# A change to a kernel

A Trainium2 kernel in raw Bass. Each change is traced through the code before it is run; then its result is given, and at the end why.

## The inputs

From the reference program:

~~~python
D_MODEL = 1024
BATCH = 1
SEQ = 256
DEPTH = 1
N_META = 16
D_MIX = D_MODEL
D_HYENA = D_MIX // 2
D_HGRN = D_MIX - D_HYENA
HYENA_ORDER = 2
SHORT_CONV = 3
FILTER_EMB = 33
FILTER_BANDS = (FILTER_EMB - 1) // 2
FILTER_HIDDEN = 64
DECAY_TARGET = 1e-2
FAST_DECAY_PCT = 0.3
SLOW_DECAY_PCT = 1.5
HGRN_HEAD_DIM = 128
HGRN_HEADS = D_HGRN // HGRN_HEAD_DIM
CHUNK = 64
N_GROUPS = 8
EXPERTS_PER_GROUP = 8
N_EXPERTS = N_GROUPS * EXPERTS_PER_GROUP
TOP_K = 2
D_EXPERT = D_MODEL // 2
MOE_BLOCK = 128
D_HYENA_PROJ = (HYENA_ORDER + 1) * D_HYENA
D_HGRN_PROJ = 5 * D_HGRN
D_IN_PROJ = D_HYENA_PROJ + D_HGRN_PROJ
EPS = 1e-6
DEPTH_2 = 2
N_MEM = 256
N_BRANCH = 5
BRANCH_WIDTH = D_MODEL // 2
N_HEADS = 4
HEAD_DIM = BRANCH_WIDTH // N_HEADS
SB_BLOCK = 128
GMLP_BLOCK = 128
GM_GROUPS = 4
CONV_WIDTH = 4
ROPE_BASE = 10000.0
_first_inputs = second_inputs
_narrow_inputs = second_inputs
_drawn_inputs = setup_inputs
def setup_inputs(seed=0):
    out = dict(first_inputs(seed))
    for name, value in second_inputs(seed + 1).items():
        if name != "x":
            out[name + "_2"] = value
    return out
def setup_inputs(seed=0):
    import zlib
    import numpy as np
    out = dict(_drawn_inputs(seed))
    spreads = {}
    factors = {'lb_bwd': 4.615,
     'b_fgate_2': 26.088,
     'hgrn_norm': 3.975,
     'filt_freq': 3.375,
     'hyena_norm': 2.772,
     'norm_ffn': 3.011}
    for name, (base, spread) in spreads.items():
        noise = np.random.default_rng([zlib.crc32(name.encode()), seed]).standard_normal(out[name].shape)
        drawn = base * np.exp(spread * noise) if base else spread * noise
        out[name] = jnp.asarray(drawn.astype(out[name].dtype))
    for name, factor in factors.items():
        out[name] = (out[name] * factor).astype(out[name].dtype)
    return out
~~~

## The kernel

This version passes the check below. Parts that the changes do not touch are left out, as marked.

~~~python
import math
from contextlib import ExitStack
import numpy as np
import concourse.bass as bass
from concourse import mybir
F32 = mybir.dt.float32
I32 = mybir.dt.int32
ALU = mybir.AluOpType
ACT = mybir.ActivationFunctionType
AX = mybir.AxisListType.X
P = 128
D = 1024
KD = D // P
SEQ = 256
META = 16
T = META + SEQ
HALF = D // 2
HY = 3 * HALF // P
HG = 5 * HALF // P
CH = 64
PADT = (-META) % CH
TP = T + PADT
NCH = TP // CH
NF = T
TW = [P, P, T - 2 * P]
# ... lines 26 to 29 left out
FE = HALF
LAYERS = 2
NH, HD = 4, 128
# ... lines 33 to 36 left out
TWO_PI_HI = 6.28125
TWO_PI_LO = 2 * math.pi - 6.28125
BIG = 1e30
SCALE = HD ** -0.5
# ... lines 41 to 47 stand in the diff
ON_TOKENS = ("mem_v", "sb_v", "ml_v", "rt_v", "gm_v")
MERGE_ORDER = (4, 0, 1, 3, 2)
SHARED_W = 28300
class Pack:
    def __init__(self):
        self.parts, self.at, self.n = [], {}, 0
# ... lines 54 to 57 left out
        self.at[name] = (self.n, a.shape[1])
# ... lines 59 to 66 left out
def shape_constants():
    c = Pack()
    i = np.arange(P)
    c.add("ident", np.eye(P))
    c.add("ones", np.ones((P, P)))
# ... lines 72 to 152 left out
class Chain:
    def __init__(self, eng, sem):
        self.eng, self.sem, self.base, self.n = eng, sem, 0, 0
    def tick(self, ins):
        self.n += 1
        ins.then_inc(self.sem, 1)
    def link(self, ins):
        self.tick(ins)
        self.eng.wait_ge(self.sem, self.base + self.n)
    def turn(self, i, per, start):
        self.base, self.n = start + i * per, 0
    def end_turn(self, per):
        assert self.n == per, (self.sem, self.n)
class Layout:
    def __init__(self, arena, at=0):
        self.arena, self.at = arena, at
    def take(self, *dims):
        n = int(np.prod(dims))
        v = self.arena[:, self.at:self.at + n]
        self.at += n
        if len(dims) == 2:
            v = v.rearrange("p (a b) -> p a b", b=dims[1])
        elif len(dims) == 3:
            v = v.rearrange("p (a b c) -> p a b c", b=dims[1], c=dims[2])
        return v
def norm_squares(act, src, squares, done):
    act.activation(squares, src, ACT.Square).then_inc(done, 1)
def norm_sum(pe, ones, squares, n, out, done):
    for k in range(n):
        last = pe.matmul(out, ones, squares[:, k, :], start=(k == 0), stop=(k == n - 1))
    last.then_inc(done, 1)
def norm_rstd(act, chain, out, total, width, eps, done):
    chain.link(act.activation(out, total, ACT.Ln, bias=eps, scale=1.0 / width))
    act.activation(out, out, ACT.Exp, scale=-0.5).then_inc(done, 1)
def build_program(nc, d, spot, stop_after=None):
    with ExitStack() as ctx:
        named = {}
        def sem(name):
            if name not in named:
                named[name] = nc.alloc_semaphore(name)
            return named[name]
        ring = ctx.enter_context(nc.sbuf_tensor("ring", [P, RING, WSLOT], F32))
        arena = ctx.enter_context(nc.sbuf_tensor("arena", [P, SHARED_W], F32))
        rounds = ctx.enter_context(nc.sbuf_tensor("rounds", [P, 2], I32))
        pos_i = ctx.enter_context(nc.sbuf_tensor("pos_i", [P, SEQ], I32))
        ps = ctx.enter_context(nc.psum_tensor("ps", [P, 8, 512], F32))
# ... lines 199 to 205 left out
        rstd = lay.take(T)
# ... lines 207 to 210 left out
        def P1(name, i=None, rows=P):
            at, w = spot["first"][name]
            return param1[0:rows, at:at + w] if i is None else param1[0:rows, at + i:at + i + 1]
        ident, ones, eps = C("ident"), C("ones"), C("eps")
        m1 = Layout(arena, free_at)
        four = m1.take(4, 3, NF)
        cosm, sinm, icos, isin = (four[:, j] for j in range(4))
        conv = m1.take(HY, T)
        hg = m1.take(HG, TP)
        assert m1.at <= SHARED_W, m1.at
        scratch = ring[:, RING1:RING, :].rearrange("p a b -> p (a b)")
# ... lines 222 to 225 left out
        padded4 = padded.rearrange("p a b -> p (a b)")[:, 0:4 * T].rearrange("p (a b) -> p a b", b=T)
        assert m2.at <= 2 * WSLOT
        def xr(v):
            return v.rearrange("p a b -> p (a b)")
# ... lines 230 to 239 left out
        JOB_AT, STEP_OF, JOB_ENDS, at = {}, {}, [], 0
# ... lines 241 to 320 left out
        JEXP_AT = {"sb_z": (0, 1), "xa_z": (4, 1), "ml_z": (8, 1), "rt_z": (12, 1), "gm_z": (16, 1)}
# ... lines 322 to 340 left out
        def layers_sync(sp):
            sp.dma_start(pos_i[:, :], d["positions"].partition_broadcast(P)).then_inc(sem("in_pos"), 16)
            with sp.Fori(0, LAYERS) as l:
                w2 = d["w_layers"]
                for u in range(NU):
# ... lines 346 to 349 left out
                    sp.dma_start(ring[:, s, 0:width], w2[bass.ds(l * NU + u, 1), :, 0:width].rearrange("a p n -> (a p) n")).then_inc(sem(f"w3_in{s}"), 16)
# ... lines 351 to 353 left out
        def layers_pe(pe):
            pe.sem_inc(sem("job"), JOBS)
# ... lines 356 to 358 left out
            with pe.Fori(0, LAYERS) as l:
# ... lines 360 to 363 left out
                def strip(name, s, lhs=an):
# ... lines 365 to 621 left out
        def layers_act(act):
# ... lines 623 to 626 left out
            with act.Fori(0, LAYERS) as l:
# ... lines 628 to 631 left out
                def take(name, i, dst, scale=None):
                    j = job(name, i)
                    job_done(act, l, j)
                    src = ps[:, j % 2, :] if name in ON_TOKENS else ps[:, j % 2, 0:SEQ]
                    if name == "ml_v":
                        src = src.rearrange("p (h n) -> p h n", h=NH)
                    ins = act.mul(dst, src, scale) if scale else act.copy(dst, src)
                    ins.then_inc(sem(f"job_out{j % 2}"), 1)
# ... lines 640 to 741 left out
                def head_rstd(tag):
                    w(f"{tag}_var", 1, 1)
                    link(act.activation(xr(hn_r), ps[:, 4:6, :].rearrange("p a b -> p (a b)"), ACT.Ln, bias=eps))
                    act.activation(xr(hn_r), xr(hn_r), ACT.Exp, scale=-0.5).then_inc(sem(f"{tag}_r"), 1)
# ... lines 746 to 755 left out
                act.activation(xr(gm_v), xr(gm_v), ACT.Gelu_apprx_tanh).then_inc(sem("gm_gelu"), 1)
                unit_evacuated(act, l, "gm_u")
                act.activation(xr(gm_u), xr(gm_u), ACT.Gelu_apprx_tanh).then_inc(sem("gm_gelu"), 1)
# ... lines 759 to 775 left out
                for i in range(KD):
                    j = OUT_AT + i
                    job_done(act, l, j)
                    act.activation(post_sq[:, i, :], ps[:, j % 2, 0:SEQ], ACT.Square).then_inc(sem("post_sq"), 1)
                    act.copy(post[:, i, :], ps[:, j % 2, 0:SEQ]).then_inc(sem(f"job_out{j % 2}"), 1)
                w("ss_post", 1, 1)
                norm_rstd(act, lc, rstd[:, 0:SEQ], ps[:, 2, 0:SEQ], D, eps, sem("post_r"))
                lc.end_turn(per)
        def layers_dve(dve):
            vc = Chain(dve, sem("dve_layer_chain"))
            link, tick = vc.link, vc.tick
# ... lines 787 to 803 left out
            with dve.Fori(0, LAYERS) as l:
# ... lines 805 to 807 left out
                def gate(name, i, dst):
                    j = job(name, i)
                    at, step = JEXP_AT[name]
# ... lines 811 to 819 left out
                for k in range(KD):
                    dve.scalar_tensor_tensor(an[:, k, :], x_tok[:, k, :], P2("norm_pre", k), rstd[:, 0:SEQ], ALU.mult, ALU.mult).then_inc(sem("pre_n"), 1)
# ... lines 822 to 858 left out
                def convolve(name, hd):
# ... lines 860 to 863 left out
                    for t in range(1, 4):
                        ins = dve.scalar_tensor_tensor(dst, wide[:, i, t:t + SEQ], P2(tap, 4 * t + hd), dst, ALU.mult, ALU.add)
# ... lines 866 to 962 left out
                def head_centre(src, tag):
                    w(f"{tag}_mean", 1, 1)
                    dve.tensor_tensor(xr(src), xr(src), ps[:, 2:4, :].rearrange("p a b -> p (a b)"), ALU.subtract).then_inc(sem(f"{tag}_c"), 1)
                def head_scale(src, tag, y, done):
                    w(f"{tag}_c", 1, 1)
                    w(f"{tag}_r", 1, 1)
                    link(dve.tensor_tensor(xr(src), xr(src), xr(hn_r), ALU.mult))
                    dve.tensor_tensor(xr(y), xr(y), xr(src), ALU.mult).then_inc(sem(done), 1)
# ... lines 971 to 981 left out
                def rt_front(hd):
                    w("rk_ps", NH, hd + 1)
                    dve.tensor_scalar(xr(rt_kw), ps[:, 3, 0:2 * P], C("rt_wend")[:, hd:hd + 1], None, ALU.mult).then_inc(sem("rt_kw"), 1)
# ... lines 985 to 1017 left out
                dve.tensor_tensor(gm_v, gm_v, gm_rows[:, 1, :].unsqueeze(1).to_broadcast([P, 2, HALF]), ALU.add).then_inc(sem("gm_n"), 1)
                head_scale(rt_q, "rth", y_all[:, 3], "rt_y")
# ... lines 1020 to 1025 left out
                for g in range(4):
                    link(dve.tensor_tensor(gm_x, ps[:, 6 + g // 2, (g % 2) * SEQ:(g % 2 + 1) * SEQ].rearrange("p (n t) -> p n t", n=2),
                                           gm_rows[:, 2, g * P:(g + 1) * P].unsqueeze(1).to_broadcast([P, 2, P]), ALU.add))
                    link(dve.tensor_tensor(xr(gm_x), xr(gm_x), gm_u[:, g, :], ALU.mult))
                    dve.tensor_tensor(y_all[:, 2, g, :], y_all[:, 2, g, :], xr(gm_x), ALU.mult).then_inc(sem("gm_y"), 1)
# ... lines 1031 to 1048 left out
                for k in range(KD):
                    tick(dve.scalar_tensor_tensor(post[:, k, :], post[:, k, :], P2("norm_post", k), rstd[:, 0:SEQ], ALU.mult, ALU.mult))
                dve.wait_ge(vc.sem, vc.base + vc.n)
                dve.tensor_tensor(x_tok, x_tok, post, ALU.add).then_inc(sem("x_out"), 1)
# ... lines 1053 to 1074 stand in the diff
        router = e1.take(KD, NG + NE)
        logits = e1.take(2, NG + NE)
        pick = e1.take(2, NE)
        slot_of = e1.take(2, NE)
# ... lines 1079 to 1088 left out
        assert e1.at <= SHARED_W
        x_tok = h[:, :, META:T]
        an = a[:, :, 0:SEQ]
        def xr(v):
            return v.rearrange("p a b -> p (a b)")
        block_one = nc.Block()
        block = block_one.__enter__()
        def job_evacuated(eng, j):
            eng.wait_ge(sem(f"strip_out{j % 2}"), j // 2 + 1)
# ... lines 1098 to 1100 left out
        def _(sp):
# ... lines 1102 to 1106 left out
            sp.dma_start(xr(h), d["h"]).then_inc(sem("in_h"), 16)
            sp.dma_start(fw3[0:64, :, :], d["filt_w3"].rearrange("k (a b) -> k a b", b=HALF)).then_inc(sem("in_w3"), 16)
            sp.dma_start(xr(window), d["features"][:, T:T + 3 * HALF]).then_inc(sem("in_w3"), 16)
            sp.dma_start(four.rearrange("p a b c -> p (a b c)"), d["fourier"]).then_inc(sem("in_four"), 16)
            for u in range(10):
                if u >= RING1:
                    sp.wait_ge(sem("strip"), 4 * (u - RING1 + 1))
                sp.dma_start(ring[:, u % RING1, :], d["w_first"][u]).then_inc(sem(f"w1_in{u % RING1}"), 16)
            def expert_unit(v, g, free):
                s = (v + 2) % RING
                sp.wait_ge(sem("unit_free"), free + v + 1)
# ... lines 1118 to 1138 left out
        def _(pe):
            def strip(j, unit, s, rhs, n):
                if j % 4 == 0:
                    pe.wait_ge(sem(f"w1_in{unit % RING1}"), 16 * (unit // RING1 + 1))
# ... lines 1143 to 1147 left out
                last.then_inc(sem("strip"), 1)
# ... lines 1149 to 1152 left out
            norm_sum(pe, ones, a, KD, ps[:, 3, 0:T], sem("ss_mix"))
# ... lines 1154 to 1158 left out
            for tt in range(3):
                for c in range(4):
                    if n >= 4:
                        pe.wait_ge(sem("filt"), n - 3)
                    pe.matmul(ps[0:TW[tt], 4 + n % 4, :], hid[0:64, tt * P:tt * P + TW[tt]], fw3[0:64, c, :],
# ... lines 1164 to 1166 left out
            for j in range(4):
                strip(j, j // 4, j % 4, lambda k: a[:, k, :], T)
# ... lines 1169 to 1171 left out
            for o in range(2):
                for part, basis in ((0, cosm), (1, sinm)):
                    for ft in range(3):
                        if n >= 4:
                            pe.wait_ge(sem("spectrum"), n - 3)
                        else:
                            pe.wait_ge(sem("filt"), 12)
                        for tt in range(3):
                            last = pe.matmul(ps[0:TW[ft], 4 + n % 4, :], basis[0:TW[tt], tt, ft * P:ft * P + TW[ft]],
                                             filt[0:TW[tt], tt, 2 * part + o, :], start=(tt == 0), stop=(tt == 2))
                        last.then_inc(sem("spectrum_ps"), 1)
# ... lines 1183 to 1212 stand in the diff
                        for part, basis in ((0, icos), (1, isin)):
# ... lines 1214 to 1241 stand in the diff
                    pe.wait_ge(sem("keys_t"), it)
# ... lines 1243 to 1267 stand in the diff
                    if c != (NCH - 1 if bwd else 0):
                        i = c if bwd else c - 1
# ... lines 1270 to 1281 stand in the diff
            pe.sem_inc(sem("unit_free"), 2)
            norm_sum(pe, ones, a[:, :, 0:SEQ], KD, ps[:, 2, 0:SEQ], sem("ss_ffn"))
            pe.wait_ge(sem("normed_ffn"), KD)
            pe.wait_ge(sem("in_router"), 16)
# ... lines 1286 to 1291 left out
            for tt in range(2):
                for k in range(KD):
                    if n >= 4:
                        pe.wait_ge(sem("xn"), n - 3)
                    pe.transpose(ps[:, 3 + n % 4, 0:P], a[:, k, tt * P:(tt + 1) * P], ident).then_inc(sem("xn_ps"), 1)
# ... lines 1297 to 1299 left out
            pe.matmul(ps[:, 7, NE:2 * NE], ones, chosen[:, 0, :], start=True, stop=False)
            pe.matmul(ps[:, 7, NE:2 * NE], C("before"), chosen[:, 1, :], start=False, stop=True)
            pe.matmul(ps[:, 7, 2 * NE:3 * NE], ones, chosen[:, 0, :], start=True, stop=False)
            pe.matmul(ps[:, 7, 2 * NE:3 * NE], ones, chosen[:, 1, :], start=False, stop=True).then_inc(sem("slots_ps"), 1)
            pe.wait_ge(sem("rounds"), 1)
            n_rounds = pe.value_load(rounds[0:1, 0:1], min_val=1, max_val=SEQ // CAP)
            with pe.Fori(0, n_rounds) as r:
                with pe.Fori(0, NGRP) as g:
# ... lines 1308 to 1318 left out
                    for v in range(8):
# ... lines 1320 to 1326 left out
                        last.then_inc(sem("unit_free"), 1)
# ... lines 1328 to 1332 left out
                    for v in range(8, 12):
# ... lines 1334 to 1340 left out
                        last.then_inc(sem("unit_free"), 1)
# ... lines 1342 to 1347 left out
            norm_sum(pe, ones, an, KD, ps[:, 0, 0:SEQ], sem("ss_final"))
        @block.scalar
        def _(act):
            ac = Chain(act, sem("act_chain"))
            act.wait_ge(sem("in_h"), 16)
            norm_squares(act, xr(h), xr(a), sem("sq_mix"))
            act.wait_ge(sem("in_const"), 16)
            act.wait_ge(sem("ss_mix"), 1)
            norm_rstd(act, ac, rstd, ps[:, 3, 0:T], D, eps, sem("rstd_mix"))
# ... lines 1357 to 1359 left out
            for j in range(HY + HG):
                if j == 4:
                    for n in range(12):
                        o, part, ft = n // 6, n // 3 % 2, n % 3
                        act.wait_ge(sem("spectrum_ps"), n + 1)
                        act.copy(spectra[0:TW[ft], ft, 2 * o + part, :], ps[0:TW[ft], 4 + n % 4, :]).then_inc(sem("spectrum"), 1)
                    act.wait_ge(sem("lb_diff"), 1)
                    act.activation(lb[:, :, 0, :], lb[:, :, 0, :], ACT.Exp).then_inc(sem("lb_exp"), 1)
                act.wait_ge(sem("strip"), j + 1)
                if j < HY:
# ... lines 1370 to 1373 left out
                    act.copy(padded[:, j % 4, 1:T + 1], strip_at(j)).then_inc(sem(f"strip_out{j % 2}"), 1)
                elif 24 <= j < 28:
                    act.wait_ge(sem("hg_zero"), 1)
                    act.copy(hg[:, j - HY, PADT:TP], strip_at(j)).then_inc(sem(f"strip_out{j % 2}"), 1)
                else:
# ... lines 1379 to 1389 stand in the diff
            def head_rstd(hd):
                act.wait_ge(sem("ss_head"), hd + 1)
                norm_rstd(act, ac, head_sq[:, hd, :], ps[:, HEAD_BANKS[hd], 0:T], P, eps, sem("rstd_head"))
            for step in range(2 * NH + 1):
                new, old, b = step, step - 1, step % 2
                if new < 2 * NH:
                    act.wait_ge(sem("forget"), new + 1)
                    act.activation(f_lf[:, b, PADT:TP], f_lf[:, b, PADT:TP], ACT.Ln).then_inc(sem("log_f"), 1)
                if old >= 0:
# ... lines 1399 to 1405 stand in the diff
                    act.activation(f_kk[:, b, :], f_rel[:, b, :], ACT.Exp, scale=-1.0).then_inc(sem("scan_exp"), 1)
                    act.activation(f_qe[:, b, :], f_cum[:, b, :], ACT.Exp).then_inc(sem("scan_exp"), 1)
                    act.activation(f_kd[:, b, :], f_kd[:, b, :], ACT.Exp).then_inc(sem("scan_exp"), 1)
                    last_of = f_cum[:, b, 0:TP:CH] if b else f_cum[:, b, CH - 1:TP:CH]
# ... lines 1410 to 1417 stand in the diff
            act.wait_ge(sem("strip_out1"), 20)
            act.dma_start(xr(router), d["router"]).then_inc(sem("in_router"), 16)
            norm_squares(act, x_tok, an, sem("sq_ffn"))
            act.wait_ge(sem("ss_ffn"), 1)
            norm_rstd(act, ac, rstd[:, 0:SEQ], ps[:, 2, 0:SEQ], D, eps, sem("rstd_ffn"))
            for n in range(2 * KD):
                act.wait_ge(sem("xn_ps"), n + 1)
                act.copy(xn[:, n // KD, (n % KD) * P:(n % KD + 1) * P], ps[:, 3 + n % 4, 0:P]).then_inc(sem("xn"), 1)
# ... lines 1426 to 1430 left out
            with act.Fori(0, n_rounds) as r:
                with act.Fori(0, NGRP) as g:
                    it = act.snap(r * NGRP + g)
                    act.wait_ge(sem("back_ps"), it + 1)
                    act.copy(back, ps[:, 7, 0:SEQ]).then_inc(sem("back"), 1)
                    act.wait_ge(sem("unit_free"), it * 12 + 6 + 4)
                    act.activation(gate_e, ps[:, 0, :], ACT.Exp, scale=-1.0).then_inc(sem("gate_exp"), 1)
                    act.wait_ge(sem("mid_ps"), it + 1)
                    act.copy(xr(mid_t), ps[:, 6, :]).then_inc(sem("mid_t"), 1)
# ... lines 1440 to 1442 left out
            norm_rstd(act, ac, rstd[:, 0:SEQ], ps[:, 0, 0:SEQ], D, eps, sem("rstd_final"))
        @block.vector
        def _(dve):
            vc = Chain(dve, sem("dve_chain"))
            link, tick = vc.link, vc.tick
# ... lines 1448 to 1450 left out
            for i in range(2):
# ... lines 1452 to 1459 left out
                if i == 0:
                    dve.wait_ge(sem("rstd_mix"), 1)
                    dve.wait_ge(sem("ss_mix"), 1)
                    for k in range(KD):
                        dve.scalar_tensor_tensor(a[:, k, :], h[:, k, :], P1("norm_mix", k), rstd, ALU.mult, ALU.mult).then_inc(sem("normed_mix"), 1)
            dve.wait_ge(sem("in_w3"), 32)
            n = 0
            for tt in range(3):
                for c in range(4):
                    dve.wait_ge(sem("filt_ps"), n + 1)
                    dve.tensor_tensor(filt[0:TW[tt], tt, c, :], ps[0:TW[tt], 4 + n % 4, :], window[0:TW[tt], tt, :], ALU.mult).then_inc(sem("filt"), 1)
# ... lines 1471 to 1473 left out
            for rows, tiles in ((P, slice(0, 2)), (TW[2], slice(2, 3))):
                fwd = filt[0:rows, tiles, 0:2, :].rearrange("p t o n -> p t (o n)")
                bwd = filt[0:rows, tiles, 2:4, :].rearrange("p t o n -> p t (o n)")
                dve.tensor_tensor(bwd, fwd, bwd, ALU.subtract).then_inc(sem("filt_sd"), 1)
                dve.wait_ge(sem("filt_sd"), 1 if rows == P else 3)
                dve.scalar_tensor_tensor(fwd, fwd, 2.0, bwd, ALU.mult, ALU.subtract).then_inc(sem("filt_sd"), 1)
            raw = P1("lb").rearrange("p (d r h) -> p d r h", d=2, r=2)
            dve.tensor_tensor(lb[:, :, 0, :], raw[:, :, 1, :], raw[:, :, 0, :], ALU.subtract).then_inc(sem("lb_diff"), 1)
# ... lines 1482 to 1486 left out
            link(dve.memset(hg[:, :, 0:PADT], 0.0))
            dve.memset(hg[:, 0:1, 0:1], 0.0).then_inc(sem("hg_zero"), 1)
            for j in range(HY + HG):
                if j < HY:
                    job_evacuated(dve, j)
                    src = padded[:, j % 4, :]
                    y = conv[:, j, :]
                    link(dve.tensor_scalar(y, src[:, 0:T], P1("conv_w", j), P1("conv_b", j), ALU.mult, ALU.add))
                    link(dve.scalar_tensor_tensor(y, src[:, 1:T + 1], P1("conv_w", HY + j), y, ALU.mult, ALU.add))
                    dve.scalar_tensor_tensor(y, src[:, 2:T + 2], P1("conv_w", 2 * HY + j), y, ALU.mult, ALU.add).then_inc(sem("convolved"), 1)
# ... lines 1497 to 1499 left out
                elif not 24 <= j < 28:
                    dve.wait_ge(sem("strip_exp"), j - HY + 1 - (4 if j >= 28 else 0))
                    e = sig[:, j % 2, :]
                    y = hg[:, j - HY, PADT:TP]
                    link(dve.tensor_scalar(e, e, 1.0, None, ALU.add))
                    out = sem(f"strip_out{j % 2}")
                    if 16 <= j < 24:
                        dve.reciprocal(y, e).then_inc(out, 1)
# ... lines 1508 to 1550 stand in the diff
                link(dve.scalar_tensor_tensor(o, o, P1("hgrn_norm", hd), head_sq[:, hd, :], ALU.mult, ALU.mult))
                dve.tensor_tensor(hg[:, hd, PADT:TP], o, hg[:, 16 + hd, PADT:TP], ALU.mult).then_inc(sem("mixed_hg"), 1)
            for step in range(2 * NH + 1):
                new, old = step, step - 1
                if new < 2 * NH:
                    hd, bwd, b = new // 2, new % 2, new % 2
                    if new >= 2:
                        dve.wait_ge(sem("scan_ps"), new - 1)
                        if bwd:
                            save_head(new - 2)
                    s = hg[:, 4 + 4 * bwd + hd, PADT:TP]
                    link(dve.tensor_scalar(f_lf[:, b, PADT:TP], s, lb[:, bwd, 1, hd:hd + 1], lb[:, bwd, 0, hd:hd + 1], ALU.mult, ALU.add))
                    dve.tensor_scalar(f_k[:, b, PADT:TP], f_lf[:, b, PADT:TP], -1.0, 1.0, ALU.mult, ALU.add).then_inc(sem("forget"), 1)
# ... lines 1564 to 1570 stand in the diff
                    order = slice(None, None, -1) if bwd else slice(None)
                    cum, rel = f_cum[:, b, :], f_rel[:, b, :]
                    link(dve.tensor_tensor_scan(cum[:, order], C("run"), f_lf[:, b, :][:, order], 0.0, ALU.mult, ALU.add))
                    c3 = cum.rearrange("p (c t) -> p c t", t=CH)
                    mid_at, end_at = (CH - 1 - CH // 2, 0) if bwd else (CH // 2, CH - 1)
# ... lines 1576 to 1585 stand in the diff
                        for i in (2, 1):
                            link(dve.scalar_tensor_tensor(st[:, i, :], st[:, i + 1, :], dec[:, i + 1:i + 2], u[:, i, :], ALU.mult, ALU.add))
                        dve.scalar_tensor_tensor(st[:, 0, :], st[:, 1, :], dec[:, 1:2], u[:, 0, :], ALU.mult, ALU.add).then_inc(sem("state"), 1)
                    else:
                        link(dve.tensor_copy(st[:, 0, :], u[:, 0, :]))
# ... lines 1591 to 1606 stand in the diff
                dve.wait_ge(sem("strip"), j + 1)
                dve.tensor_tensor(h[:, c, META:T], h[:, c, META:T], ps[:, j % 2, 0:SEQ], ALU.add).then_inc(sem(f"strip_out{j % 2}"), 1)
            dve.wait_ge(sem("ss_ffn"), 1)
            dve.wait_ge(sem("rstd_ffn"), 1)
            for k in range(KD):
                dve.scalar_tensor_tensor(an[:, k, :], x_tok[:, k, :], P1("norm_ffn", k), rstd[:, 0:SEQ], ALU.mult, ALU.mult).then_inc(sem("normed_ffn"), 1)
# ... lines 1613 to 1616 left out
            def first_max(values, best, hot, t1):
                link(dve.tensor_reduce(best, values, AX, ALU.max))
                link(dve.tensor_tensor(t1, values, bc(best, 8), ALU.is_ge))
                link(dve.tensor_scalar(t1, t1, -64.0, 64.0, ALU.mult, ALU.add))
                link(dve.tensor_tensor(t1, t1, eight, ALU.add))
                link(dve.tensor_reduce(hot[:, :, 0:1], t1, AX, ALU.min))
# ... lines 1623 to 1625 left out
            g_hot, e_sel, e1_hot, e2_hot, t1 = sm(3), sm(4), sm(5), sm(6), sm(8)
# ... lines 1627 to 1629 left out
            link(dve.tensor_copy(xr(logits), ps[:, 7, 0:2 * (NG + NE)]))
            lg, le = logits[:, :, 0:NG], logits[:, :, NG:NG + NE]
            first_max(lg, g_max, g_hot, t1)
            link(dve.tensor_tensor(sm(2), lg, bc(g_max, 8), ALU.subtract))
# ... lines 1634 to 1637 left out
            first_max(e_sel, e1_max, e1_hot, t1)
            link(dve.scalar_tensor_tensor(e_sel, e1_hot, -BIG, e_sel, ALU.mult, ALU.add))
            first_max(e_sel, e2_max, e2_hot, t1)
            dve.tensor_tensor(second, e2_max, e1_max, ALU.subtract).then_inc(sem("route_arg"), 1)
# ... lines 1642 to 1651 left out
            def spread(out, per_expert):
                for tt in range(2):
                    ins = dve.tensor_tensor(out[:, tt, :].rearrange("p (g e) -> p g e", g=NG), g_hot[:, tt, :].unsqueeze(2).to_broadcast([P, NG, EPG]),
# ... lines 1655 to 1671 left out
            with dve.Fori(0, n_rounds) as r:
                with dve.Fori(0, NGRP) as g:
# ... lines 1674 to 1679 left out
                    for tt in range(2):
                        ins = dve.tensor_tensor(weighted[:, tt, :].rearrange("p (e s) -> p e s", e=GRP), onehot[:, tt, :].rearrange("p (e s) -> p e s", e=GRP),
# ... lines 1682 to 1684 left out
                    for j in range(2):
                        dve.tensor_copy(xr(xg[:, 4 * j:4 * j + 4, :]), ps[:, 4 + j, :]).then_inc(sem("xg"), 1)
# ... lines 1687 to 1691 left out
                    dve.wait_ge(sem("unit_free"), it * 12 + 6 + 8)
                    dve.tensor_tensor(mid, gate_e, ps[:, 1, :], ALU.mult).then_inc(sem("mid"), 1)
                    dve.wait_ge(sem("unit_free"), it * 12 + 6 + 12)
# ... lines 1695 to 1703 left out
                dve.tensor_scalar(xr(slot_of), xr(slot_of), -float(CAP), None, ALU.add).then_inc(sem("round_end"), 1)
# ... lines 1705 to 1708 left out
            for k in range(KD):
                dve.scalar_tensor_tensor(x_tok[:, k, :], x_tok[:, k, :], P1("norm_final", k), rstd[:, 0:SEQ], ALU.mult, ALU.mult).then_inc(sem("x_final"), 1)
# ... lines 1711 to 1798 left out
~~~

## The check

Each version is built for the chip and then run in the instruction-level simulator with its race detector on. The run must end, and the outputs must be finite and agree with the reference within bounds. A version can fail by a data race, a semaphore race, a deadlock, NaN or inf, wrong values, a read of memory that it has not written, or a refusal by the build. The simulator fills memory that was never written with NaN and refuses most reads of bytes that still belong to an earlier tile.

## Change 1, to the kernel above

~~~diff
--- before.py
+++ after.py
@@ -41,7 +41,7 @@
 WSLOT = 4096
 RING = 6
 RING1 = 4
-HEAD_BANKS = (0, 1, 7, 2)
+HEAD_BANKS = (2, 3, 5, 7)
 RING2 = 3
 UNIT_GROUPS = [("sb_q",), ("sb_k",), ("sb_v",), ("sb_z",), ("mem_k", "xa_q"), ("mem_v",), ("xa_z",), ("ml_q", "ml_k"),
                ("ml_v",), ("ml_o",), ("ml_z",), ("rt_q", "rt_k"), ("rt_v",), ("gm_v",), ("rt_z", "gm_u"), ("gm_z",)]
@@ -1053,22 +1053,22 @@
                 w("x_out", 1, 1)
                 vc.end_turn(per)
         spectra = m1.take(3, 4, HALF)
-        tail = m1.at - 3 * 4 * HALF
         assert m1.at <= SHARED_W, m1.at
         m4 = Layout(filt.rearrange("p a b c -> p (a b c)"))
         zt = m4.take(3, HALF)
         yf = m4.take(3, 2, HALF)
         prod = m4.take(2, HALF)
-        m5 = Layout(arena, tail)
+        assert m4.at <= 3 * 4 * HALF
+        m5 = Layout(ring[:, RING1 - 2:RING1, :].rearrange("p a b -> p (a b)"))
         f_k, f_lf, f_cum, f_rel, f_q, f_kk, f_qe, f_kd = (m5.take(2, TP) for _ in range(8))
         kd_t = m5.take(NCH - 1, P)
-        assert m5.at <= SHARED_W, m5.at
-        m6 = Layout(scratch)
-        vt = m6.take(NCH, HALF)
+        vt = m5.take(NCH, HALF)
+        assert m5.at <= 2 * WSLOT
+        m6 = Layout(scratch, m4.at)
         sc_m = m6.take(2, TP)
         states = m6.take(2, (NCH - 1) * P)
         decay = m6.take(2, NCH)
-        head_sq = m6.take(4, T)
+        head_sq, hyena_sq = a[:, 0:4, :], a[:, 4:8, :]
         assert m6.at <= 2 * WSLOT
         e1 = Layout(arena, free_at)
         xn = e1.take(2, D)
@@ -1183,30 +1183,31 @@
                         n += 1
             for j in range(4, HY + HG):
                 strip(j, j // 4, j % 4, lambda k: a[:, k, :], T)
-            pe.wait_ge(sem("strip"), HY + HG)
-            pe.sem_inc(sem("unit_free"), 2)
-            for o in range(2):
-                pe.wait_ge(sem("z"), 4 * (o + 1))
-                if o == 0:
-                    pe.wait_ge(sem("spectrum"), 12)
-                for tt in range(3):
-                    if tt == 2:
-                        pe.wait_ge(sem("zt"), 3 * o + 1)
-                    for c in range(4):
-                        last = pe.transpose(ps[0:TW[tt], 2 + tt % 2, c * P:(c + 1) * P], conv[:, c, tt * P:tt * P + TW[tt]], ident)
-                    last.then_inc(sem("zt_ps"), 1)
-                pe.wait_ge(sem("zt"), 3 * (o + 1))
-                for ft in range(3):
-                    n = 3 * o + ft
-                    if n >= 2:
-                        pe.wait_ge(sem("yf"), n - 1)
+            def conv_stage(n):
+                o, k = n // 8, n % 8
+                if k == 0:
+                    pe.wait_ge(sem("z"), 4 * (o + 1))
+                    if o == 0:
+                        pe.wait_ge(sem("spectrum"), 12)
+                    for tt in range(3):
+                        if tt == 2:
+                            pe.wait_ge(sem("zt"), 3 * o + 1)
+                        for c in range(4):
+                            last = pe.transpose(ps[0:TW[tt], 2 + tt % 2, c * P:(c + 1) * P], conv[:, c, tt * P:tt * P + TW[tt]], ident)
+                        last.then_inc(sem("zt_ps"), 1)
+                elif k < 4:
+                    ft = k - 1
+                    pe.wait_ge(sem("zt"), 3 * (o + 1))
+                    if 3 * o + ft >= 1:
+                        pe.wait_ge(sem("yf"), 3 * o + ft)
                     for part, basis in ((0, cosm), (1, sinm)):
                         for tt in range(3):
-                            last = pe.matmul(ps[0:TW[ft], 4 + 2 * (n % 2) + part, :], basis[0:TW[tt], tt, ft * P:ft * P + TW[ft]],
+                            last = pe.matmul(ps[0:TW[ft], 4 + part, :], basis[0:TW[tt], tt, ft * P:ft * P + TW[ft]],
                                              zt[0:TW[tt], tt, :], start=(tt == 0), stop=(tt == 2))
                     last.then_inc(sem("uf_ps"), 1)
-                pe.wait_ge(sem("yf"), 3 * (o + 1))
-                for c in range(4):
+                else:
+                    c = k - 4
+                    pe.wait_ge(sem("yf"), 3 * (o + 1))
                     if c >= 2:
                         pe.wait_ge(sem("z"), 4 * (o + 1) + c - 1)
                     for ft in range(3):
@@ -1214,28 +1215,28 @@
                             last = pe.matmul(ps[:, 2 + c % 2, 0:T], yf[0:TW[ft], ft, part, c * P:(c + 1) * P],
                                              basis[0:TW[ft], ft, :], start=(ft == 0 and part == 0), stop=(ft == 2 and part == 1))
                     last.then_inc(sem("conv_ps"), 1)
+            conv_stage(0)
             for c in range(NCH):
                 job_evacuated(pe, 26)
                 job_evacuated(pe, 27)
                 if c >= 2:
                     pe.wait_ge(sem("vt"), c - 1)
                 elif c == 0:
-                    pe.wait_ge(sem("z"), 12)
+                    pe.wait_ge(sem("spectrum"), 12)
                 for hd in range(NH):
-                    last = pe.transpose(ps[0:CH, 4 + c % 2, hd * P:(hd + 1) * P], hg[:, 12 + hd, c * CH:(c + 1) * CH], ident)
+                    last = pe.transpose(ps[0:CH, 6 + c % 2, hd * P:(hd + 1) * P], hg[:, 12 + hd, c * CH:(c + 1) * CH], ident)
                 last.then_inc(sem("vt_ps"), 1)
-            pe.wait_ge(sem("sq_hy"), 1)
-            job_evacuated(pe, HY + HG - 2)
-            norm_sum(pe, ones, padded4, 4, ps[:, 0, 0:T], sem("ss_hy"))
+            conv_stage(1)
+            conv_stage(2)
             def head_sum(hd):
                 pe.wait_ge(sem("sq_head"), hd + 1)
-                if hd == 0:
-                    pe.wait_ge(sem("rstd_hy"), 1)
                 pe.matmul(ps[:, HEAD_BANKS[hd], 0:T], ones, head_sq[:, hd, :], start=True, stop=True).then_inc(sem("ss_head"), 1)
+            job_evacuated(pe, HY + HG - 2)
+            job_evacuated(pe, HY + HG - 1)
             for it in range(2 * NH):
                 hd, bwd = it // 2, it % 2
                 b = it % 2
-                out = 5 + hd % 2
+                out = 1
                 pe.wait_ge(sem("scan_in"), it + 1)
                 if it >= 1:
                     pe.wait_ge(sem("scores"), it)
@@ -1243,25 +1244,29 @@
                 if it == 0:
                     pe.wait_ge(sem("vt"), NCH)
                 for c in range(NCH):
-                    last = pe.matmul(ps[0:CH, 2, c * CH:(c + 1) * CH], f_kk[:, b, c * CH:(c + 1) * CH],
+                    last = pe.matmul(ps[0:CH, 6, c * CH:(c + 1) * CH], f_kk[:, b, c * CH:(c + 1) * CH],
                                      f_q[:, b, c * CH:(c + 1) * CH], start=(c == 0), stop=(c == NCH - 1), skip_group_check=True)
                 last.then_inc(sem("scores_ps"), 1)
                 for i in range(NCH - 1):
                     c = i + bwd
-                    last = pe.transpose(ps[0:CH, 3, i * P:(i + 1) * P], f_kd[:, b, c * CH:(c + 1) * CH], ident)
+                    last = pe.transpose(ps[0:CH, 7, i * P:(i + 1) * P], f_kd[:, b, c * CH:(c + 1) * CH], ident)
                 last.then_inc(sem("keys_ps"), 1)
+                if 3 * it + 3 < 16:
+                    conv_stage(3 * it + 3)
                 pe.wait_ge(sem("keys_t"), it + 1)
                 if it >= 1:
                     pe.wait_ge(sem("state"), it)
                 for i in range(NCH - 1):
                     c = i + bwd
-                    last = pe.matmul(ps[:, 4, i * P:(i + 1) * P], kd_t[0:CH, i, :], vt[0:CH, c, hd * P:(hd + 1) * P],
+                    last = pe.matmul(ps[:, 0, i * P:(i + 1) * P], kd_t[0:CH, i, :], vt[0:CH, c, hd * P:(hd + 1) * P],
                                      start=(i == 0), stop=(i == NCH - 2), skip_group_check=True)
                 last.then_inc(sem("state_ps"), 1)
+                if 3 * it + 4 < 16:
+                    conv_stage(3 * it + 4)
                 pe.wait_ge(sem("scores"), it + 1)
                 pe.wait_ge(sem("state"), it + 1)
-                if hd >= 2 and not bwd:
-                    pe.wait_ge(sem("head"), hd - 1)
+                if hd >= 1 and not bwd:
+                    pe.wait_ge(sem("head"), hd)
                 for c in range(NCH):
                     last = pe.matmul(ps[:, out, c * CH:(c + 1) * CH], vt[0:CH, c, hd * P:(hd + 1) * P],
                                      sc_m[0:CH, b, c * CH:(c + 1) * CH], start=(c == 0 and not bwd), stop=False, skip_group_check=True)
@@ -1270,12 +1275,18 @@
                         last = pe.matmul(ps[:, out, c * CH:(c + 1) * CH], states[:, b, i * P:(i + 1) * P],
                                          f_qe[:, b, c * CH:(c + 1) * CH], start=False, stop=False, skip_group_check=True)
                 last.then_inc(sem("scan_ps"), 1)
-                if bwd and hd >= 1:
-                    head_sum(hd - 1)
+                if 3 * it + 5 < 16:
+                    conv_stage(3 * it + 5)
+                if it == 6:
+                    pe.wait_ge(sem("sq_hy"), 1)
+                    norm_sum(pe, ones, hyena_sq, 4, ps[:, 4, 0:T], sem("ss_hy"))
+                if it == 7:
+                    for head in range(NH - 1):
+                        head_sum(head)
             head_sum(NH - 1)
             pe.wait_ge(sem("mixed_hg"), NH)
             pe.wait_ge(sem("mixed_hy"), NH)
-            pe.sem_inc(sem("unit_free"), 2)
+            pe.sem_inc(sem("unit_free"), 4)
             for j in range(HY + HG, HY + HG + KD):
                 strip(j, j // 4, j % 4, lambda k: conv[:, k, META:T] if k < 4 else hg[:, k - 4, TP - SEQ:TP], SEQ)
             pe.wait_ge(sem("sq_ffn"), 1)
@@ -1379,11 +1390,7 @@
                     act.activation(sig[:, j % 2, :], strip_at(j), ACT.Exp, scale=-1.0).then_inc(sem("strip_exp"), 1)
             for c in range(NCH):
                 act.wait_ge(sem("vt_ps"), c + 1)
-                act.copy(vt[0:CH, c, :], ps[0:CH, 4 + c % 2, :]).then_inc(sem("vt"), 1)
-            act.wait_ge(sem("z"), 12)
-            act.activation(xr(padded4), xr(conv[:, 0:4, :]), ACT.Square).then_inc(sem("sq_hy"), 1)
-            act.wait_ge(sem("ss_hy"), 1)
-            norm_rstd(act, ac, rstd, ps[:, 0, 0:T], HALF, eps, sem("rstd_hy"))
+                act.copy(vt[0:CH, c, :], ps[0:CH, 6 + c % 2, :]).then_inc(sem("vt"), 1)
             def head_squares(hd):
                 act.wait_ge(sem("head"), hd + 1)
                 act.activation(head_sq[:, hd, :], hg[:, 4 + hd, PADT:TP], ACT.Square).then_inc(sem("sq_head"), 1)
@@ -1399,7 +1406,7 @@
                     act.wait_ge(sem("keys_ps"), old + 1)
                     if old >= 1:
                         act.wait_ge(sem("state_ps"), old)
-                    act.copy(xr(kd_t[0:CH]), ps[0:CH, 3, 0:(NCH - 1) * P]).then_inc(sem("keys_t"), 1)
+                    act.copy(xr(kd_t[0:CH]), ps[0:CH, 7, 0:(NCH - 1) * P]).then_inc(sem("keys_t"), 1)
                 if new < 2 * NH:
                     act.wait_ge(sem("cum"), new + 1)
                     act.activation(f_q[:, b, :], f_rel[:, b, :], ACT.Exp).then_inc(sem("scan_exp"), 1)
@@ -1410,8 +1417,13 @@
                     act.activation(decay[:, b, :], last_of, ACT.Exp).then_inc(sem("scan_exp"), 1)
                 if new % 2 and new >= 3:
                     head_squares(new // 2 - 1)
-                if new % 2 == 0 and new >= 4:
-                    head_rstd(new // 2 - 2)
+                if new == 6:
+                    act.wait_ge(sem("z"), 12)
+                    act.activation(hyena_sq, conv[:, 0:4, :], ACT.Square).then_inc(sem("sq_hy"), 1)
+            act.wait_ge(sem("ss_hy"), 1)
+            norm_rstd(act, ac, rstd, ps[:, 4, 0:T], HALF, eps, sem("rstd_hy"))
+            for hd in range(NH - 1):
+                head_rstd(hd)
             head_squares(NH - 1)
             head_rstd(NH - 1)
             act.wait_ge(sem("strip_out0"), 20)
@@ -1508,43 +1520,43 @@
                     else:
                         link(dve.reciprocal(e, e))
                         dve.tensor_tensor(y, strip_at(j), e, ALU.mult).then_inc(out, 1)
-            dve.wait_ge(sem("spectrum"), 12)
-            for o in range(2):
-                for tt in range(3):
-                    dve.wait_ge(sem("zt_ps"), 3 * o + tt + 1)
-                    dve.tensor_copy(zt[0:TW[tt], tt, :], ps[0:TW[tt], 2 + tt % 2, :]).then_inc(sem("zt"), 1)
-                for ft in range(3):
-                    n = 3 * o + ft
-                    w = TW[ft]
+            def conv_stage(n):
+                o, k = n // 8, n % 8
+                if k == 0:
+                    for tt in range(3):
+                        dve.wait_ge(sem("zt_ps"), 3 * o + tt + 1)
+                        dve.tensor_copy(zt[0:TW[tt], tt, :], ps[0:TW[tt], 2 + tt % 2, :]).then_inc(sem("zt"), 1)
+                elif k < 4:
+                    ft = k - 1
+                    n, w = 3 * o + ft, TW[ft]
                     dve.wait_ge(sem("uf_ps"), n + 1)
-                    uc, us = ps[0:w, 4 + 2 * (n % 2), :], ps[0:w, 5 + 2 * (n % 2), :]
+                    uc, us = ps[0:w, 4, :], ps[0:w, 5, :]
                     kc, ks = spectra[0:w, ft, 2 * o, :], spectra[0:w, ft, 2 * o + 1, :]
                     yc, ys = yf[0:w, ft, 0, :], yf[0:w, ft, 1, :]
                     t1, t2 = prod[0:w, 0, :], prod[0:w, 1, :]
+                    if n == 0:
+                        dve.wait_ge(sem("spectrum"), 12)
                     if n == 3:
                         dve.wait_ge(sem("conv_ps"), 4)
                     tick(dve.tensor_tensor(yc, uc, kc, ALU.mult))
                     tick(dve.tensor_tensor(t1, us, ks, ALU.mult))
                     tick(dve.tensor_tensor(ys, uc, ks, ALU.mult))
                     link(dve.tensor_tensor(t2, us, kc, ALU.mult))
-                    link(dve.tensor_tensor(yc, yc, t1, ALU.subtract))
+                    tick(dve.tensor_tensor(yc, yc, t1, ALU.subtract))
                     dve.tensor_tensor(ys, ys, t2, ALU.add).then_inc(sem("yf"), 1)
                     dve.wait_ge(sem("yf"), n + 1)
-                for c in range(4):
+                else:
+                    c = k - 4
                     z = conv[:, c, :]
                     dve.wait_ge(sem("conv_ps"), 4 * o + c + 1)
                     link(dve.scalar_tensor_tensor(z, z, P1("skip", 4 * o + c), ps[:, 2 + c % 2, 0:T], ALU.mult, ALU.add))
                     dve.tensor_tensor(z, z, conv[:, 4 * (o + 1) + c, :], ALU.mult).then_inc(sem("z"), 1)
-            dve.wait_ge(sem("z"), 12)
-            dve.wait_ge(sem("rstd_hy"), 1)
-            for c in range(4):
-                dve.scalar_tensor_tensor(conv[:, c, :], conv[:, c, :], P1("hyena_norm", c), rstd, ALU.mult, ALU.mult).then_inc(sem("mixed_hy"), 1)
             tick(dve.memset(f_k[:, :, 0:PADT], 0.0))
             link(dve.memset(f_lf[:, :, 0:PADT], 0.0))
             def save_head(it):
                 hd = it // 2
                 dve.wait_ge(sem("scan_ps"), it + 1)
-                dve.tensor_copy(hg[:, 4 + hd, PADT:TP], ps[:, 5 + hd % 2, PADT:TP]).then_inc(sem("head"), 1)
+                dve.tensor_copy(hg[:, 4 + hd, PADT:TP], ps[:, 1, PADT:TP]).then_inc(sem("head"), 1)
             def head_scale(hd):
                 dve.wait_ge(sem("rstd_head"), hd + 1)
                 o = hg[:, 4 + hd, PADT:TP]
@@ -1564,7 +1576,7 @@
                 if old >= 0:
                     dve.wait_ge(sem("scores_ps"), old + 1)
                     mask = C("anticausal" if old % 2 else "causal", CH).unsqueeze(1).to_broadcast([CH, NCH, CH])
-                    dve.tensor_tensor(sc_m[0:CH, old % 2, :].rearrange("p (c t) -> p c t", t=CH), ps[0:CH, 2, 0:TP].rearrange("p (c t) -> p c t", t=CH),
+                    dve.tensor_tensor(sc_m[0:CH, old % 2, :].rearrange("p (c t) -> p c t", t=CH), ps[0:CH, 6, 0:TP].rearrange("p (c t) -> p c t", t=CH),
                                       mask, ALU.mult).then_inc(sem("scores"), 1)
                 if new < 2 * NH:
                     dve.wait_ge(sem("log_f"), new + 1)
@@ -1576,10 +1588,12 @@
                     tick(dve.tensor_tensor(rel.rearrange("p (c t) -> p c t", t=CH), c3, c3[:, :, mid_at:mid_at + 1].to_broadcast([P, NCH, CH]), ALU.subtract))
                     dve.tensor_tensor(f_kd[:, b, :].rearrange("p (c t) -> p c t", t=CH), c3[:, :, end_at:end_at + 1].to_broadcast([P, NCH, CH]), c3,
                                       ALU.subtract).then_inc(sem("cum"), 1)
+                if 3 * step < 16:
+                    conv_stage(3 * step)
                 if old >= 0:
                     dve.wait_ge(sem("state_ps"), old + 1)
                     st = states[:, old % 2, :].rearrange("p (c n) -> p c n", n=P)
-                    u = ps[:, 4, :].rearrange("p (c n) -> p c n", n=P)
+                    u = ps[:, 0, :].rearrange("p (c n) -> p c n", n=P)
                     dec = decay[:, old % 2, :]
                     if old % 2:
                         link(dve.tensor_copy(st[:, 3, :], u[:, 3, :]))
@@ -1591,16 +1605,23 @@
                         for i in (1, 2):
                             link(dve.scalar_tensor_tensor(st[:, i, :], st[:, i - 1, :], dec[:, i:i + 1], u[:, i, :], ALU.mult, ALU.add))
                         dve.scalar_tensor_tensor(st[:, 3, :], st[:, 2, :], dec[:, 3:4], u[:, 3, :], ALU.mult, ALU.add).then_inc(sem("state"), 1)
+                if 3 * step + 1 < 16:
+                    conv_stage(3 * step + 1)
                 if new < 2 * NH:
                     dve.wait_ge(sem("scan_exp"), 5 * new + 5)
                     tick(dve.tensor_tensor(f_q[:, b, :], f_q[:, b, :], hg[:, hd, :], ALU.mult))
                     tick(dve.tensor_tensor(f_kk[:, b, :], f_kk[:, b, :], f_k[:, b, :], ALU.mult))
                     tick(dve.tensor_tensor(f_qe[:, b, :], f_qe[:, b, :], hg[:, hd, :], ALU.mult))
                     dve.tensor_tensor(f_kd[:, b, :], f_kd[:, b, :], f_k[:, b, :], ALU.mult).then_inc(sem("scan_in"), 1)
-                if new % 2 and new >= 5:
-                    head_scale(new // 2 - 2)
-            head_scale(NH - 2)
+                if 3 * step + 2 < 16:
+                    conv_stage(3 * step + 2)
             save_head(2 * NH - 1)
+            dve.wait_ge(sem("z"), 12)
+            dve.wait_ge(sem("rstd_hy"), 1)
+            for c in range(4):
+                dve.scalar_tensor_tensor(conv[:, c, :], conv[:, c, :], P1("hyena_norm", c), rstd, ALU.mult, ALU.mult).then_inc(sem("mixed_hy"), 1)
+            for hd in range(NH - 1):
+                head_scale(hd)
             head_scale(NH - 1)
             for c in range(KD):
                 j = HY + HG + c
~~~

### Trace

1. Diff inventory, in order.
- `HEAD_BANKS` becomes (2, 3, 5, 7).
- `tail` goes and `spectra` stays live. The `f_*`, `kd_t` and `vt` tiles move to ring slots 2 and 3. `sc_m`, `states` and `decay` start at `m4.at` in `scratch`. `head_sq` and `hyena_sq` become halves of `a`.
- PE: the convolution becomes `conv_stage(n)`, n = 0..15, with uf in banks 4 and 5. `sem_inc(unit_free, 2)` after the strips goes.
- PE: `conv_stage(0)` precedes the vt transposes, now in banks 6 and 7. Stages 1 and 2 follow, and the rest go inside the `it` loop. Scores use bank 6, keys bank 7, state bank 0 and out bank 1.
- PE: `ss_hy` moves to bank 4 at `it == 6`, the head sums to `it == 7`, and `unit_free` rises by 4.
- ACT: vt is copied from banks 6 and 7, keys from bank 7, the hyena squares come at `new == 6`, and the rstd work follows the loop.
- DVE: `conv_stage` calls sit inside the step loop. One `link` becomes `tick`. `save_head` reads bank 1 and the scales move to the end.

2. Space. T = 272, TP = 320, NCH = 5. Ring slots 2 and 3: 16·320 = 5120, `kd_t` 512, `vt` 2560, sum 8192 = 2·4096, which is exactly the assert's limit. `m4`: 1536 + 3072 + 1024 = 5632 ≤ 6144. `m6`: 5632 + 640 + 1024 + 10 = 7306 ≤ 8192. The place of `filt` in `scratch` is in left-out lines, so the disjointness of `m4` and `m6` is not shown.

3. Do slots 2 and 3 still hold weights when f tiles are written? They hold units 6 and 7, for strips 24 to 31. ACT waits `strip` up to 32 before the vt copies. DVE reaches its f memsets after `strip_exp` 16, which ACT posts after `strip` 32. Units 8 and 9 go to slots 0 and 1. Closed by `act.wait_ge(sem("strip"), j + 1)`.

4. Is `a` free for the squares? Its strip readers finished by `strip` 32, which ACT waited for. A later writer, `norm_squares(act, x_tok, an, ...)`, follows the `strip_out` 20 waits, which DVE meets after its last `head_scale`. No overlap in time.

5. The changed `tick` on `yc`: the next op writes `ys` and raises `yf`. PE reads `yc` after `yf`. The Trainium skill's DMA-free engine queues are strict FIFO for VectorE ("PSUM — Partial Sum Buffer"), and neither `ys` nor `t2` reads `yc`, so no read-after-write sits between the two Vector ops. FIFO start order alone is not a statement of completion order, so the cross-engine edge for `yc` rests on in-order completion. It is a residual risk, with no failure shown.

6. Start-up order, run by hand from the end of strip 31.
PE enters `conv_stage(0)`: `z` ≥ 4, `spectrum` ≥ 12, then the tt = 0 transposes into bank 2, `zt_ps` = 1, and tt = 1 into bank 3, `zt_ps` = 2. At tt = 2 stands `pe.wait_ge(sem("zt"), 3 * o + 1)`, so `zt` ≥ 1 is needed. PE issues nothing further until then, the vt transposes included.

7. Who raises `zt`? To 1, only DVE's `conv_stage(0)`: `dve.tensor_copy(zt[...]...).then_inc(sem("zt"), 1)`. Its call is `if 3 * step < 16: conv_stage(3 * step)` in step 0. Before it, in the same step, DVE raises `forget` to 1, then runs `dve.wait_ge(sem("log_f"), new + 1)`, so `log_f` ≥ 1, then the scan and `cum`. DVE therefore needs `log_f` first.

8. Who raises `log_f`? ACT's step 0: `act.activation(f_lf...Ln).then_inc(sem("log_f"), 1)`. Before the step loop ACT runs `for c in range(NCH): act.wait_ge(sem("vt_ps"), c + 1)`. At c = 0 it needs `vt_ps` ≥ 1.

9. Who raises `vt_ps`? PE, in the loop `for c in range(NCH)` after `conv_stage(0)`. PE is held at tt = 2 inside that stage with `vt_ps` = 0. So PE waits for `zt` 1 from DVE, DVE waits for `log_f` 1 from ACT, and ACT waits for `vt_ps` 1 from PE. Could the first DVE op come earlier by another path? No: the old code ran the `zt` copies on DVE directly after the strips and before the scan loop, and that block is removed. No initial increment of `zt`, `log_f` or `vt_ps` appears in the printed lines, and no schedule avoids the cycle, since each engine's stream is in order.

10. Rest of the schedule, supposing the start were passed. Stage 3 at `it` = 0 needs `yf` 2, given by DVE stage 2 at the end of step 0. Stage 8 at the end of `it` = 1 needs `z` 8, given by stage 7 in step 2. Stage 15 in `it` = 4 meets DVE step 5, so `z` = 12 precedes ACT's wait at `new == 6`. These do not hang.

11. Banks. Bank 1: `it` = 2 waits `head` 1, raised by `save_head(1)` at DVE step 3, and `it` = 6 waits `head` 3. Bank 0: `state` ≥ it. Bank 6: `scores` ≥ it. Bank 7: `keys_t` ≥ it, and head 3's sum comes after `keys_t` 8. Banks 2, 3 and 5 at `it` = 7 follow `sq_hy`, hence `z` 12. Bank 4 is last read at stage 11. The strips of banks 0 and 1 are closed by the two `job_evacuated` calls before the loop.

12. `unit_free`: 4 then 2 makes 6, matching `it * 12 + 6`. The release follows `mixed_hg` and `mixed_hy`, after the last reads of slots 2 to 5.

13. Weighing. The three-way cycle of steps 6 to 9 is certain on every schedule, rests wholly on printed lines, and comes before any interleaved stage completes. The `tick` of step 5 and the unseen place of `filt` are only possible faults, and they are met later. The forecast is a deadlock: PE on `zt` ≥ 1, DVE on `log_f` ≥ 1, ACT on `vt_ps` ≥ 1.

Verdict before the run: it deadlocks (chance of passing: 3 in 100).

### Result

The version deadlocked.

~~~text
DeadlockException: Deadlock detected!
simulate(): machine quiescent with 31 timeline(s) still parked — deadlock:
  core 0 I-1497: parked on SemWait { wait: SyncWait { sync_type: semaphore, id: 134, ant_name: Some("vt_ps"), wait_mode: sem_ge_imm, wait_value: Some(1), wait_reg: None }, receive_overhead_ns: 8 }
  core 0 I-1964: parked on SemWait { wait: SyncWait { sync_type: semaphore, id: 184, ant_name: Some("log_f"), wait_mode: sem_ge_imm, wait_value: Some(1), wait_reg: None }, receive_overhead_ns: 7 }
[cut]
~~~

## Why change 1 failed

Another version passed the same check. Against the failing version:

~~~diff
--- before.py
+++ after.py
@@ -1215,7 +1215,6 @@
                             last = pe.matmul(ps[:, 2 + c % 2, 0:T], yf[0:TW[ft], ft, part, c * P:(c + 1) * P],
                                              basis[0:TW[ft], ft, :], start=(ft == 0 and part == 0), stop=(ft == 2 and part == 1))
                     last.then_inc(sem("conv_ps"), 1)
-            conv_stage(0)
             for c in range(NCH):
                 job_evacuated(pe, 26)
                 job_evacuated(pe, 27)
@@ -1226,8 +1225,8 @@
                 for hd in range(NH):
                     last = pe.transpose(ps[0:CH, 6 + c % 2, hd * P:(hd + 1) * P], hg[:, 12 + hd, c * CH:(c + 1) * CH], ident)
                 last.then_inc(sem("vt_ps"), 1)
-            conv_stage(1)
-            conv_stage(2)
+            for n in range(3):
+                conv_stage(n)
             def head_sum(hd):
                 pe.wait_ge(sem("sq_head"), hd + 1)
                 pe.matmul(ps[:, HEAD_BANKS[hd], 0:T], ones, head_sq[:, hd, :], start=True, stop=True).then_inc(sem("ss_head"), 1)
~~~

The failing version puts `conv_stage(0)` before the vt transposes on PE, and three engines then wait in a circle.

- PE: at `tt == 2` it meets `pe.wait_ge(sem("zt"), 3 * o + 1)`, that is `zt` ≥ 1, with `vt_ps` still 0.
- ACT: it meets `act.wait_ge(sem("vt_ps"), c + 1)` at c = 0, ahead of its scan loop.
- DVE: in step 0 it posts `forget` and meets `dve.wait_ge(sem("log_f"), new + 1)`. Its `conv_stage(0)`, the source of `zt` 1, stands after that wait. `log_f` comes only from ACT's scan loop.

The message prints I-1497 parked on `vt_ps` ≥ 1 and I-1964 on `log_f` ≥ 1. The PE wait on `zt` is likely among the cut lines.

The repair removes the early `conv_stage(0)` and runs stages 0 to 2 after the vt loop. PE then posts `vt_ps`, ACT finishes vt and posts `log_f`, and DVE goes on to the `zt` copies. That cures the cycle; no wait is dropped.

The rule, an in-order wait whose increment stands behind it in the cycle, comes from the code. A chip would hang too (not run): the Trainium skill's page "Debugging Trainium Hangs" lists an unsatisfiable set of semaphore waits as a cause of hangs.

The trace in hindsight. The forecast was right. Steps 6 to 9 decided it: they find `zt`, `log_f` and `vt_ps` each at 0 with each wait asking for 1, and two of those three waits are printed in the message. The recount agrees on 8192 words in ring slots 2 and 3, 7306 in `scratch`, `strip_exp` 16 and `unit_free` 4 + 2 = 6. Step 2 left the place of `filt` open because its lines are left out. Step 5 left the changed `tick` on `yc` open as a possible fault; the passing version keeps that `tick` and passed the simulator, which settles nothing for the chip. The pass also agrees with step 10, which found no later hang.

To carry over. When a stage that hands data back and forth between two engines is moved ahead of other work on one of them, find each wait inside it and follow the partner's stream from its current place to the matching increment, through every third engine it waits on.
